# A change to a kernel

A Trainium2 kernel in raw Bass. Each change is traced through the code before it is run; then its result is given, and at the end why.

## The inputs

From the reference program:

~~~python
D_MODEL = 1024
BATCH = 1
SEQ = 4096
DEPTH = 1
DEC_BATCH = 8
DEC_SEQ = 8
PAST_LEN = 1024
PAGE_SIZE = 128
HEAD_DIM = 64
ROT_DIM = HEAD_DIM // 4
ROPE_THETA = 500000.0
EPS = 1e-6
A_HEADS = 6
A_KV_HEADS = 2
DILATED_PATTERNS = ((128, 1), (512, 4), (2048, 16))
WIN_MAX = max(w for w, _ in DILATED_PATTERNS)
B_HEADS = 6
B_KV_HEADS = 2
IDX_HEADS = 8
IDX_DIM = 64
TOPK_MAX = 256
Q_BLOCK = 128
C_HEADS = 4
MEM_LEN = 256
A_Q = A_HEADS * HEAD_DIM
A_KV = A_KV_HEADS * HEAD_DIM
B_Q = B_HEADS * HEAD_DIM
B_KV = B_KV_HEADS * HEAD_DIM
C_Q = C_HEADS * HEAD_DIM
MIX_WIDTH = A_Q + B_Q + C_Q
SPLIT_SIZES = (A_Q, A_KV, A_KV, A_Q, B_Q, B_KV, B_KV, IDX_HEADS * IDX_DIM, IDX_DIM, IDX_HEADS, B_Q, C_Q, C_Q)
SPLIT_POINTS = tuple(int(v) for v in np.cumsum(SPLIT_SIZES)[:-1])
IN_WIDTH = sum(SPLIT_SIZES)
kernel_name = 'hymba_dilated_dsa_memory_step'
_drawn_inputs = setup_inputs
def setup_inputs(seed: int = 0) -> dict:
    key = jax.random.key(seed)
    ks = jax.random.split(key, 20)
    f32 = jnp.float32
    n_pages = PAST_LEN // PAGE_SIZE
    n_phys = (DEC_BATCH * n_pages * 5) // 4
    lw = min(WIN_MAX, PAST_LEN)
    nrm = lambda k, shape, scale=1.0: jax.random.normal(k, shape, f32) * scale
    page_table = jax.random.permutation(ks[10], n_phys)[: DEC_BATCH * n_pages].reshape(DEC_BATCH, n_pages).astype(jnp.int32)
    return {
        'x_prompt': nrm(ks[0], (BATCH, SEQ, D_MODEL)),
        'x_sample': nrm(ks[1], (DEC_BATCH, DEC_SEQ, D_MODEL)),
        'mem_prompt': nrm(ks[2], (BATCH, MEM_LEN, D_MODEL)),
        'cache_win_k': nrm(ks[3], (DEPTH, DEC_BATCH, lw, A_KV_HEADS, HEAD_DIM)),
        'cache_win_v': nrm(ks[4], (DEPTH, DEC_BATCH, lw, A_KV_HEADS, HEAD_DIM)),
        'cache_dsa_k': nrm(ks[5], (DEPTH, n_phys, PAGE_SIZE, B_KV_HEADS, HEAD_DIM)),
        'cache_dsa_v': nrm(ks[6], (DEPTH, n_phys, PAGE_SIZE, B_KV_HEADS, HEAD_DIM)),
        'cache_idx_k': nrm(ks[7], (DEPTH, n_phys, PAGE_SIZE, IDX_DIM)),
        'cache_mem_k': nrm(ks[8], (DEPTH, DEC_BATCH, MEM_LEN, C_HEADS, HEAD_DIM)),
        'cache_mem_v': nrm(ks[9], (DEPTH, DEC_BATCH, MEM_LEN, C_HEADS, HEAD_DIM)),
        'page_table': page_table,
        'g_in': 1.0 + nrm(ks[11], (DEPTH, D_MODEL), 0.01),
        'w_in': nrm(ks[12], (DEPTH, D_MODEL, IN_WIDTH), D_MODEL ** -0.5),
        'w_out': nrm(ks[13], (DEPTH, MIX_WIDTH, D_MODEL), MIX_WIDTH ** -0.5),
        'g_mem': 1.0 + nrm(ks[14], (DEPTH, D_MODEL), 0.01),
        'w_mem_kv': nrm(ks[15], (DEPTH, D_MODEL, 2 * C_Q), D_MODEL ** -0.5),
        'g_final': 1.0 + nrm(ks[16], (D_MODEL,), 0.01),
    }
def setup_inputs(seed=0):
    import zlib
    import numpy as np
    out = dict(_drawn_inputs(seed))
    spreads = {}
    factors = {'g_in': 5.516, 'g_mem': 5.765, 'g_final': 5.715}
    for name, (base, spread) in spreads.items():
        noise = np.random.default_rng([zlib.crc32(name.encode()), seed]).standard_normal(out[name].shape)
        drawn = base * np.exp(spread * noise) if base else spread * noise
        out[name] = __import__('jax').numpy.asarray(drawn.astype(out[name].dtype))
    for name, factor in factors.items():
        out[name] = (out[name] * factor).astype(out[name].dtype)
    return out
~~~

## The kernel

This version passes the check below. Parts that the changes do not touch are left out, as marked.

~~~python
import math
from contextlib import ExitStack
import numpy as np
import concourse.bass as bass
from concourse import mybir
F32 = mybir.dt.float32
BF16 = mybir.dt.bfloat16
U16 = mybir.dt.uint16
I32 = mybir.dt.int32
ALU = mybir.AluOpType
ACT = mybir.ActivationFunctionType
AX = mybir.AxisListType
P = 128
D = 1024
SEQ = 4096
NT = SEQ // P
NSEQ = 8
TDEC = 8
NDEC = NSEQ * TDEC
# ... lines 20 to 22 left out
HD = 64
MEM = 256
EPS = 1e-6
TOPK = 256
KD = D // P
SCALE = HD ** -0.5
IDX_SCALE = HD ** -0.5 * 8 ** -0.5
NEG = -1.0e30
# ... lines 31 to 127 stand in the diff
        def sb(name, shape, dt=F32):
            return ctx.enter_context(nc.sbuf_tensor("t_" + name, shape, dt))
        def sem(name):
            return ctx.enter_context(nc.semaphore("t_" + name))
        w = sb("w", [P, KD, ZW])
        g = sb("g", [P, KD])
        ident = sb("ident", [P, P])
        rope = sb("rope", [P, NT + 1, 2 * ROT])
        x = sb("x", [P, 2, D])
        junk = sb("junk", [P, D])
        ssq, ms, sd, rstd = (sb(n, [P, 2]) for n in ("ssq", "ms", "sd", "rstd"))
        xT = sb("xT", [P, 2, KD, P])
        z = sb("z", [P, 2, ZW])
        turned_a = sb("turned_a", [P, 25, ROT])
        turned_b = sb("turned_b", [P, 25, ROT])
# ... lines 143 to 152 stand in the diff
        x_turned, xT_ready, z_ready, z_out = (sem(n) for n in ("x_turned", "xT_ready", "z_ready", "z_out"))
        rope_step, roped, pairs_packed, z_turned, qT_ready = (
            sem(n) for n in ("rope_step", "roped", "pairs_packed", "z_turned", "qT_ready"))
        gated = sem("gated")
# ... lines 157 to 162 stand in the diff
            both = z[:, p, a:a + 2 * (b - a)].rearrange("q (s r) -> q s r", s=2)[:, :, 0:n * HD]
# ... lines 164 to 173 stand in the diff
                at = bass.ts(t, P)
                zz = z[0:rows, p, :]
                pieces = []
                if sample:
                    pieces += [(outs["win_k_s"], AK, 128), (outs["win_v_s"], AV, 128), (outs["dsa_k_s"], BK, 128),
                               (outs["dsa_v_s"], BV, 128), (outs["idx_k_s"], IK, 64)]
                else:
                    pieces += [(scr["akv"][at, :], AK, 256), (outs["dsa_k"][at, :], BK, 128),
                               (outs["dsa_v"][at, :], BV, 128), (outs["idx_k"][at, :], IK, 64)]
                sp.dma_start(scr["iw"][at, :], z[:, p, IW:IW + 8]).then_inc(z_stored[p], 16)
                for dst, c, n in pieces:
                    sp.dma_start(dst, zz[:, c:c + n]).then_inc(z_stored[p], 16)
                sp.wait_ge(qT_ready, 4 * (2 * u + p + 1))
                sp.dma_start(scr["qkT"][bass.ts(t, P), :], qT[:, p, :]).then_inc(qT_stored[p], 16)
# ... lines 188 to 216 stand in the diff
            sp.wait_ge(z_stored[1], 16 * 8 * NLAST)
        @block.scalar
        def _(act):
            def square(u, p):
                act.wait_ge(x_in[p], 16 * (u + 1))
                act.activation(junk[:, :], x[:, p, :], ACT.Square, accum_out=ssq[:, p:p + 1]).then_inc(squared, 1)
# ... lines 223 to 241 stand in the diff
            def pack(u, p):
                act.wait_ge(roped, 2 * u + p + 1)
                for i, a in ((0, AQ), (3, BQ)):
                    src = z[:, p, a:a + 6 * HD].rearrange("q (s h d) -> q h s d", s=2, h=3)
                    dst = packed[:, p, i:i + 3, :].rearrange("q h (s d) -> q h s d", s=2)
                    act.activation(dst, src, ACT.Copy).then_inc(pairs_packed, 1)
# ... lines 248 to 274 stand in the diff
                dve.wait_ge(squared, 2 * u + p + 1)
                dve.tensor_scalar(ms[:, p:p + 1], ssq[:, p:p + 1], 1.0 / D, EPS, ALU.mult, ALU.add)\
                    .then_inc(mean_done, 1)
# ... lines 278 to 292 stand in the diff
                    n = 16 if pair else 9
                    v = heads(p, AQ, 8, BQ) if pair else heads(p, IQ, 9)
                    ta, tb = turned_a[:, part:part + n, :], turned_b[:, part:part + n, :]
                    if pair:
# ... lines 297 to 306 left out
                    last = dve.tensor_tensor(cut(tb, 8, 16), cut(v, 0, 8), trig(24, 32), ALU.mult)
# ... lines 308 to 312 left out
                dve.tensor_scalar(z[:, p, IW:IW + 8], z[:, p, IW:IW + 8], IDX_SCALE, None, ALU.mult)\
                    .then_inc(roped, 1)
            def qT_out(u, p, start=False):
                for i in range(4):
                    n = 4 if i < 3 else T_N - 12
                    dve.wait_ge(z_turned, 4 * (2 * u + p) + i + 1)
                    if i == 0 and not start:
# ... lines 320 to 352 stand in the diff
                pe.wait_ge(x_in[p], 16 * (u + 1))
                for k in range(KD):
                    if k % 4 == 0 and not start:
                        pe.wait_ge(xT_ready, 2 * (2 * u + p) + k // 4 - 1)
# ... lines 357 to 398 stand in the diff
    def __init__(self, unit, pair, blocks, kind, last):
        self.unit, self.pair, self.blocks, self.kind, self.last = unit, pair, blocks, kind, last
class Unit:
    def __init__(self, kind, which, r, n):
        self.kind, self.which, self.r, self.n = kind, which, r, n
# ... lines 404 to 406 left out
def attend_window(nc, ins, outs, scr):
    units = [Unit("A", which, r, n) for which, d in enumerate(DILATIONS)
             for n in range(SEQ // (P * d)) for r in range(d)]
    units += [Unit("C", 0, 0, t) for t in range(NT)]
    items = [(u, i) for u, U in enumerate(units) for i in range(U.pairs)]
# ... lines 412 to 415 left out
    GROUPS = NT // 8
    FILL = 12
    with ExitStack() as ctx:
        def sb(name, shape, dt=F32):
            return ctx.enter_context(nc.sbuf_tensor("w_" + name, shape, dt))
        def sem(name):
            return ctx.enter_context(nc.semaphore("w_" + name))
        akT, aq, cq = sb("akT", [P, SEQ]), sb("aq", [P, 3, SEQ]), sb("cq", [P, 2, SEQ])
        v = [sb(f"v{d}", [P, NT, P]) for d in DILATIONS]
        ckT, cv = sb("ckT", [P, 2, MEM]), sb("cv", [P, 2, MEM])
        ident, band, none = sb("ident", [P, P]), sb("band", [P, 2 * P]), sb("none", [P, 2 * P])
        S = sb("S", [P, 4, 2, 2 * P])
        PT = sb("PT", [P, 2, 4, P])
        o = sb("o", [P, 3, PW])
        linv = sb("linv", [P, 2, 4])
        SC = [[ctx.enter_context(nc.psum_tensor(f"w_SC{a}{s}", [P, 2 * P], F32)) for s in range(2)]
              for a in range(2)]
        TP = [ctx.enter_context(nc.psum_tensor(f"w_TP{i}", [P, 4, P], F32)) for i in range(2)]
        OP = [ctx.enter_context(nc.psum_tensor(f"w_OP{i}", [P, 8, HD], F32)) for i in range(2)]
        const_in, c_in = sem("const_in"), sem("c_in")
# ... lines 436 to 440 left out
        stored = [sem(f"stored{i}") for i in range(3)]
        block = ctx.enter_context(nc.Block())
        def bank(k, s):
            return SC[k % 2][s][:, :]
        @block.sync
        def _(sp):
            qkT = scr["qkT"]
            sp.dma_start(ident[:, :], ins["ident"]).then_inc(const_in, 16)
            sp.dma_start(band[:, :], ins["band"]).then_inc(const_in, 16)
# ... lines 450 to 466 left out
            sp.dma_start(ckT[:, :, :], scr["mem_kT"].rearrange("p (h n) -> p h n", h=2)).then_inc(c_in, 16)
            sp.dma_start(cv[:, :, :], outs["mem_v"].rearrange("(t p) c -> p t c", p=P)).then_inc(c_in, 16)
# ... lines 469 to 473 left out
        def _(pool):
            pool.memset(none[:, :], 0.0).then_inc(zeroed, 1)
            for u, U in enumerate(units):
                pool.wait_ge(o_out, u + 1)
                if U.kind == "A":
                    d = DILATIONS[U.which]
                    rows = scr["part"][U.which * SEQ:(U.which + 1) * SEQ, :].rearrange("(n p r) c -> n r p c", p=P, r=d)
                    pool.dma_start(rows[U.n, U.r, :, :], o[:, u % 3, :]).then_inc(stored[u % 3], 16)
                else:
                    pool.dma_start(scr["o"][U.n * P:(U.n + 1) * P, 768:1024], o[:, u % 3, 0:4 * HD])\
                        .then_inc(stored[u % 3], 16)
            for i in range(3):
                pool.wait_ge(stored[i], 16 * len(range(i, NU, 3)))
        @block.tensor
        def _(pe):
# ... lines 489 to 516 left out
            def turn(k):
# ... lines 518 to 522 left out
                for b in U.blocks:
                    for s in range(2):
                        mm = pe.transpose(TP[k % 2][:, 2 * b + s, :], S[:, k % 4, s, b * P:(b + 1) * P], ident[:, :])
                mm.then_inc(p_turned, 1)
            def values(k):
# ... lines 528 to 532 left out
                for s in range(2):
                    for b in U.blocks:
# ... lines 535 to 541 left out
                        mm = pe.matmul(OP[u % 2][:, h, :], PT[:, k % 2, 2 * b + s, :], val,
                                       start=(b == U.blocks[0]), stop=(b == 1))
                mm.then_inc(pv_done, 1)
# ... lines 545 to 550 left out
            pe.wait_ge(const_in, 32)
# ... lines 552 to 562 left out
        def _(dve):
            def bias(k):
# ... lines 565 to 567 left out
                if i == 0 and u >= 3:
                    dve.wait_ge(stored[u % 3], 16 * (u // 3))
# ... lines 570 to 598 left out
        def _(act):
# ... lines 600 to 609 left out
            def out(u):
# ... lines 611 to 615 left out
                else:
                    act.wait_ge(inverted, u - (NU - NT) + 1)
                    for h in range(4):
                        mm = act.activation(o[:, u % 3, h * HD:(h + 1) * HD], OP[u % 2][:, h, :], ACT.Copy,
                                            scale=linv[:, u % 2, h:h + 1])
# ... lines 621 to 634 left out
ZS, ZP, ZC, CN, CN_JUNK = 45, 49, 53, 61, 65
# ... lines 636 to 639 left out
def attend_sparse(nc, ins, outs, scr):
# ... lines 641 to 717 left out
    with ExitStack() as ctx:
        def sb(name, shape, dt=F32):
            return ctx.enter_context(nc.sbuf_tensor("p_" + name, shape, dt))
        def sem(name):
            return ctx.enter_context(nc.semaphore("p_" + name))
        ikT, bkT, bv = sb("ikT", [P, SEQ]), sb("bkT", [P, SEQ]), sb("bv", [P, NT, P])
        ident, causal = sb("ident", [P, P]), sb("causal", [P, P])
        iq, iw = sb("iq", [P, 2, 8, P]), sb("iw", [P, 2, 8])
        bq = sb("bq", [P, 2, HEADS, P])
        S = sb("S", [P, 3, SEQ])
# ... lines 728 to 736 left out
        PT = sb("PT", [P, 2, 4, P])
# ... lines 738 to 749 left out
        TP = [ctx.enter_context(nc.psum_tensor(f"p_TP{i}", [P, 4, P], F32)) for i in range(2)]
        OP = [ctx.enter_context(nc.psum_tensor(f"p_OP{i}", [P, 512], F32)) for i in range(2)]
        const_in, cleared, passed = sem("const_in"), sem("cleared"), sem("passed")
# ... lines 753 to 756 left out
        stored = [sem(f"stored{p}") for p in range(2)]
# ... lines 758 to 761 left out
        step, stats, asked, told, picked = (sem(n) for n in ("step", "stats", "asked", "told", "picked"))
        block = ctx.enter_context(nc.Block())
        @block.gpsimd
        def _(pool):
            pool.memset(bq[:, :, :, :], 0.0).then_inc(cleared, 1)
# ... lines 767 to 798 left out
            def store(t):
                sp.wait_ge(o_out, HEADS * (t + 1))
                sp.dma_start(scr["o"][t * P:(t + 1) * P, 384:768], o[:, t % 2, :]).then_inc(stored[t % 2], 16)
# ... lines 802 to 836 left out
            def bank(r):
                if r >= 4:
                    kind, count = ring_users[r - 4]
                    pe.wait_ge({"B": s_biased, "I": relu_done, "U": told}[kind], count)
                return SC[r % 4]
# ... lines 842 to 1218 left out
        def sb(name, shape, dt=F32):
            return ctx.enter_context(nc.sbuf_tensor("d_" + name, shape, dt))
        def sem(name):
            return ctx.enter_context(nc.semaphore("d_" + name))
# ... lines 1223 to 1230 left out
        ident = sb("ident", [P, P])
# ... lines 1232 to 1257 left out
        step, bias_ready, stored = (sem(n) for n in ("step", "bias_ready", "stored"))
        IDX_IN, SMALL_IN = 16 * 13, 16 * 8
        block = ctx.enter_context(nc.Block())
        @block.gpsimd
        def _(pool):
            for tile in (qa, qb):
                pool.memset(tile[:, :, :], 0.0).then_inc(zeroed, 1)
            pool.memset(qc[:, :, :, :], 0.0).then_inc(zeroed, 1)
            pool.memset(vnew[:, :, :, :], 0.0).then_inc(zeroed, 1)
            pool.memset(S[:, :, KEYS:PAST + P], 0.0).then_inc(zeroed, 1)
# ... lines 1268 to 1274 left out
            def store(kind, row, column, head):
                at = {"A": 0, "B": 384, "C": 768}[kind] + head * HD
                sp.dma_start(scr["o"][SEQ:SEQ + R, at:at + HD].rearrange("(n t) d -> t n d", t=TDEC),
                             o[kind][row:row + TDEC, :, column:column + HD]).then_inc(stored, 16)
# ... lines 1279 to 1606 left out
def project_out(nc, ins, outs, scr):
    NLAST = NT // 2
    with ExitStack() as ctx:
        def sb(name, shape, dt=F32):
            return ctx.enter_context(nc.sbuf_tensor("f_" + name, shape, dt))
        def sem(name):
            return ctx.enter_context(nc.semaphore("f_" + name))
        w = sb("w", [P, KD, D])
        gf = sb("gf", [P, D])
        ident = sb("ident", [P, P])
# ... lines 1617 to 1620 left out
        junk = sb("junk", [P, D])
        ssq, ms, sd, rstd = (sb(n, [P, 2]) for n in ("ssq", "ms", "sd", "rstd"))
        tp = [ctx.enter_context(nc.psum_tensor(f"f_tp{i}", [P, 512], F32)) for i in range(2)]
        zp = [ctx.enter_context(nc.psum_tensor(f"f_zp{i}", [P, 512], F32)) for i in range(4)]
        const_in = sem("const_in")
        og_in = [sem(f"og_in{p}") for p in range(2)]
        x_in = [sem(f"x_in{p}") for p in range(2)]
        stored = [sem(f"stored{p}") for p in range(2)]
        shared, weighed, summed = sem("shared"), sem("weighed"), sem("summed")
        mixed, turned, mixT_ready, z_ready, h_ready, norm_act, norm_dve, y_ready = (
            sem(n) for n in ("mixed", "turned", "mixT_ready", "z_ready", "h_ready", "norm_act", "norm_dve",
                             "y_ready"))
        block = ctx.enter_context(nc.Block())
# ... lines 1634 to 1641 left out
        def _(sp):
            def load(u, p, start):
                last = isinstance(u, int) and u == NLAST
                rows, n = (slice(SEQ, SEQ + NDEC), NDEC) if last else (bass.ts(2 * u + p, P), P)
                if not start:
                    sp.wait_ge(turned, 4 * u + 2 * p - 2)
                if last:
                    sp.dma_start(o[0:n, p, :], scr["o"][rows, :]).then_inc(og_in[p], 16)
                else:
                    sp.dma_start(part[:, p, :, :], scr["part"].rearrange("(w t) c -> t w c", w=len(DILATIONS))[rows, :, :])\
                        .then_inc(og_in[p], 16)
                    sp.dma_start(o[:, p, 384:D], scr["o"][rows, 384:D]).then_inc(og_in[p], 16)
                sp.dma_start(gate[0:n, p, :], scr["gate"][rows, :]).then_inc(og_in[p], 16)
                if not start:
                    sp.wait_ge(h_ready, 4 * u + 2 * p - 2)
                src = ins["x_sample"] if last else ins["x_prompt"][rows, :]
                sp.dma_start(x[0:n, p, :], src).then_inc(x_in[p], 16)
# ... lines 1659 to 1669 left out
        def _(pool):
            def store(u, p, start):
                last = isinstance(u, int) and u == NLAST
                pool.wait_ge(y_ready, 2 * u + p + 1)
                if last:
                    pool.dma_start(outs["y_s"], y[0:NDEC, p, :]).then_inc(stored[p], 16)
                else:
                    pool.dma_start(outs["y_p"][bass.ts(2 * u + p, P), :], y[:, p, :]).then_inc(stored[p], 16)
            run(pool, store)
            pool.wait_ge(stored[0], 16 * (NLAST + 1))
            pool.wait_ge(stored[1], 16 * NLAST)
        @block.vector
        def _(dve):
            def combine(u, p):
# ... lines 1684 to 1698 left out
                for d in range(len(DILATIONS)):
                    last = dve.tensor_tensor(out[:, d, :, :], out[:, d, :, :],
# ... lines 1701 to 1714 left out
            def copy(u, p, start):
                for i in range(2):
                    dve.wait_ge(turned, 4 * u + 2 * p + i + 1)
                    if not start and i == 0:
                        dve.wait_ge(z_ready, 4 * u + 2 * p - 2)
                    dve.tensor_copy(mixT[:, p, i * 512:(i + 1) * 512], tp[i][:, :]).then_inc(mixT_ready, 1)
            def residual(u, p, start):
                dve.wait_ge(x_in[p], 16 * (u + 1))
                for i in range(2):
                    dve.wait_ge(z_ready, 4 * u + 2 * p + i + 1)
# ... lines 1725 to 1728 left out
            def norm(u, p):
# ... lines 1730 to 1733 left out
                dve.reciprocal(rstd[:, p:p + 1], sd[:, p:p + 1]).then_inc(norm_dve, 1)
                dve.wait_ge(norm_act, 6 * u + 3 * p + 3)
                dve.tensor_tensor(y[:, p, :], y[:, p, :], gf[:, :], ALU.mult).then_inc(y_ready, 1)
            dve.wait_ge(const_in, 16 * (KD + 2))
# ... lines 1738 to 1767 left out
        def _(act):
            def norm(u, p, start):
                act.wait_ge(h_ready, 4 * u + 2 * p + 2)
                act.activation(junk[:, :], h[:, p, :], ACT.Square, accum_out=ssq[:, p:p + 1]).then_inc(norm_act, 1)
                act.wait_ge(norm_dve, 4 * u + 2 * p + 1)
                act.activation(sd[:, p:p + 1], ms[:, p:p + 1], ACT.Sqrt).then_inc(norm_act, 1)
                if not start:
                    act.wait_ge(stored[p], 16 * u)
                act.wait_ge(norm_dve, 4 * u + 2 * p + 2)
                act.activation(y[:, p, :], h[:, p, :], ACT.Copy, scale=rstd[:, p:p + 1]).then_inc(norm_act, 1)
# ... lines 1778 to 1798 left out
        def _(pe):
            def turn(u, p, start):
                pe.wait_ge(mixed, 2 * u + p + 1)
                for k in range(KD):
                    if k % 4 == 0 and not start:
                        pe.wait_ge(mixT_ready, 4 * u + 2 * p - 1 + k // 4)
                    mm = pe.transpose(tp[k // 4][:, k % 4 * P:(k % 4 + 1) * P], o[:, p, k * P:(k + 1) * P],
                                      ident[:, :])
                    if k % 4 == 3:
                        mm.then_inc(turned, 1)
            def product(u, p, start):
                pe.wait_ge(mixT_ready, 4 * u + 2 * p + 2)
                for i in range(2):
                    if not start:
                        pe.wait_ge(h_ready, 4 * u + 2 * p - 3 + i)
                    for k in range(KD):
                        mm = pe.matmul(zp[2 * p + i][:, :], mixT[:, p, k * P:(k + 1) * P],
                                       w[:, k, i * 512:(i + 1) * 512], start=(k == 0), stop=(k == KD - 1))
                    mm.then_inc(z_ready, 1)
            pe.wait_ge(const_in, 16 * (KD + 2))
# ... lines 1819 to 1837 left out
def shape_tables():
# ... lines 1839 to 1841 left out
    pos = np.concatenate([np.arange(SEQ), PAST + np.arange(NDEC) % TDEC, np.zeros(P - NDEC)]).astype(f)
    ang = pos[:, None] * inv[None, :]
    cos, sin = np.cos(ang).astype(f), np.sin(ang).astype(f)
    rope = np.concatenate([cos, cos, -sin, sin], axis=1).reshape(NT + 1, P, 2 * ROT).transpose(1, 0, 2)
# ... lines 1846 to 1851 left out
    u, t = np.concatenate([by_partition, PAST + np.arange(TDEC)])[None, :], (np.arange(NDEC) % TDEC)[:, None]
    window_s = weight(PAST + t - u)
    row = np.arange(NDEC)
    spread = (row[:, None, None] % TDEC == row % TDEC) & (row // TDEC == np.arange(NSEQ)[:, None])
    spread = np.broadcast_to(spread, (NDEC, NSEQ, NDEC)).reshape(NDEC, -1).astype(f)
    sel = (row[:, None] // TDEC == np.arange(NSEQ))[:, :, None] & (row[:, None] % TDEC == np.arange(48) % TDEC)[:, None, :]
    sel = sel.reshape(NDEC, -1).astype(f)
# ... lines 1859 to 1865 left out
    search = search.reshape(NT, P, 6).transpose(1, 0, 2).astype(f)
# ... lines 1867 to 1870 left out
    causal_s = np.where(np.arange(TDEC)[None, :] <= t, 0.0, NEG).astype(f)
    pow2 = np.tile(2.0 ** -np.arange(SLOW_ROUNDS + 1), (P, 1)).astype(f)
    ranks = np.tile(np.arange(1, 9), (P, 1)).astype(f)
    return {"ident": np.eye(P, dtype=f), "rope": rope, "window_s": window_s, "spread": spread, "sel": sel,
# ... lines 1875 to 1881 stand in the diff
    attend_sampled(nc, ins, outs, scr)
    project_out(nc, ins, outs, scr)
_OUTS = [("y_p", (SEQ, D)), ("y_s", (NDEC, D)),
         ("win_k", (2048, 128)), ("win_v", (2048, 128)), ("win_k_s", (NDEC, 128)), ("win_v_s", (NDEC, 128)),
         ("dsa_k", (SEQ, 128)), ("dsa_v", (SEQ, 128)), ("idx_k", (SEQ, HD)),
         ("dsa_k_s", (NDEC, 128)), ("dsa_v_s", (NDEC, 128)), ("idx_k_s", (NDEC, HD)),
         ("mem_k", (MEM, 256)), ("mem_v", (MEM, 256))]
_SHAPES = [(1, SEQ, D), (NSEQ, TDEC, D), (1, 1, 2048, 2, HD), (1, 1, 2048, 2, HD), (1, NSEQ, TDEC, 2, HD),
# ... lines 1890 to 1892 left out
def kernel(**inputs):
# ... lines 1894 to 1898 left out
    views = {
        "x_prompt": (SEQ, D), "x_sample": (NDEC, D), "mem_prompt": (MEM, D),
# ... lines 1901 to 1903 left out
        "page_table": (1, NSEQ * PAGES), "g_in": (D,), "w_in": (D, ZW), "w_out": (D, D), "g_mem": (D,),
        "w_mem_kv": (D, 512), "g_final": (1, D),
    }
    arrays, ins, outs, scr = {}, {}, {}, {}
    given = {name: _np.asarray(inputs[name]).reshape(shape) for name, shape in views.items()}
    given.update(shape_tables())
    for name, a in given.items():
        a = _np.ascontiguousarray(a)
        arrays[f"in_{name}"] = a
        ins[name] = nc.dram_tensor(f"in_{name}", a.shape, _mybir.dt.from_np(a.dtype), kind="ExternalInput").ap()
    for name, shape in _OUTS:
        outs[name] = nc.dram_tensor(f"out_{name}", shape, F32, kind="ExternalOutput").ap()
    for name, shape in SCRATCH.items():
        scr[name] = nc.dram_tensor(f"scr_{name}", shape, F32, kind="Internal").ap()
# ... lines 1918 to 1921 left out
~~~

## The check

Each version is built for the chip and then run in the instruction-level simulator with its race detector on. The run must end, and the outputs must be finite and agree with the reference within bounds. A version can fail by a data race, a semaphore race, a deadlock, NaN or inf, wrong values, a read of memory that it has not written, or a refusal by the build. The simulator fills memory that was never written with NaN and refuses most reads of bytes that still belong to an earlier tile.

## Change 1, to the kernel above

~~~diff
--- before.py
+++ after.py
@@ -31,97 +31,13 @@
 FAR = -3.0e38
 AQ, AK, AV, AG, BQ, BK, BV, IQ, IK, IW, BG, CQ, CG, ZW = (
     0, 384, 512, 640, 1024, 1408, 1536, 1664, 2176, 2240, 2248, 2632, 2888, 3144)
-ZCHUNKS = [(c, min(512, ZW - c)) for c in range(0, ZW, 512)]
+ZCHUNKS = [(c, min(456, ZW - c)) for c in range(0, ZW, 456)]
 NZ = len(ZCHUNKS)
 T_IQ, T_AQ, T_BQ, T_CQ, T_AK, T_BK, T_IK, T_N = 0, 4, 7, 10, 12, 13, 14, 15
 TW = T_N * P
 ROT = 16
 WINDOW = 2048
 PATTERNS = ((128, 1), (512, 4), (2048, 16))
-def project_memory(nc, ins, outs, scr):
-    with ExitStack() as ctx:
-        def sb(name, shape, dt=F32):
-            return ctx.enter_context(nc.sbuf_tensor("m_" + name, shape, dt))
-        def sem(name):
-            return ctx.enter_context(nc.semaphore("m_" + name))
-        w = sb("w", [P, KD, 512])
-        g = sb("g", [P, KD])
-        ident = sb("ident", [P, P])
-        x = sb("x", [P, 2, D])
-        junk = sb("junk", [P, 2, D])
-        ssq, ms, sd, rstd = (sb(n, [P, 2]) for n in ("ssq", "ms", "sd", "rstd"))
-        xT = sb("xT", [P, 2, KD, P])
-        z = sb("z", [P, 2, 512])
-        mT = sb("mT", [P, 2, 2, P])
-        tr = [ctx.enter_context(nc.psum_tensor(f"m_tr{i}", [P, 4, P], F32)) for i in range(4)]
-        zp = [ctx.enter_context(nc.psum_tensor(f"m_zp{i}", [P, 512], F32)) for i in range(2)]
-        kp = [ctx.enter_context(nc.psum_tensor(f"m_kp{i}", [P, 2, P], F32)) for i in range(2)]
-        loaded, w_scaled, squared, mean_done, rstd_done = (
-            sem(n) for n in ("loaded", "w_scaled", "squared", "mean_done", "rstd_done"))
-        x_turned, xT_ready, z_ready, z_done, k_turned, kT_ready, stored = (
-            sem(n) for n in ("x_turned", "xT_ready", "z_ready", "z_done", "k_turned", "kT_ready", "stored"))
-        block = ctx.enter_context(nc.Block())
-        @block.sync
-        def _(sp):
-            sp.dma_start(x[:, :, :], ins["mem_prompt"].rearrange("(t p) d -> p t d", p=P)).then_inc(loaded, 16)
-            sp.dma_start(ident[:, :], ins["ident"]).then_inc(loaded, 16)
-            sp.dma_start(w[:, :, :], ins["w_mem_kv"].rearrange("(k p) n -> p k n", p=P)).then_inc(loaded, 16)
-            sp.dma_start(g[:, :], ins["g_mem"].rearrange("(k p) -> p k", p=P),
-                         allow_slow_non_contiguous=True).then_inc(loaded, 16)
-            for t in range(2):
-                sp.wait_ge(z_done, t + 1)
-                sp.dma_start(outs["mem_k"][t * P:(t + 1) * P, :], z[:, t, 0:256]).then_inc(stored, 16)
-                sp.dma_start(outs["mem_v"][t * P:(t + 1) * P, :], z[:, t, 256:512]).then_inc(stored, 16)
-            sp.wait_ge(kT_ready, 2)
-            sp.dma_start(scr["mem_kT"], mT[:, :, :, :].rearrange("p h t n -> p (h t n)"))\
-                .then_inc(stored, 16)
-            sp.wait_ge(stored, 5 * 16)
-        @block.scalar
-        def _(act):
-            act.wait_ge(loaded, 64)
-            for t in range(2):
-                act.activation(junk[:, t, :], x[:, t, :], ACT.Square, accum_out=ssq[:, t:t + 1]).then_inc(squared, 1)
-            act.wait_ge(mean_done, 1)
-            act.activation(sd[:, :], ms[:, :], ACT.Sqrt).then_inc(squared, 1)
-            act.wait_ge(rstd_done, 1)
-            for t in range(2):
-                act.wait_ge(z_ready, t + 1)
-                act.activation(z[:, t, :], zp[t][:, :], ACT.Copy, scale=rstd[:, t:t + 1]).then_inc(z_done, 1)
-        @block.vector
-        def _(dve):
-            dve.wait_ge(loaded, 64)
-            for k in range(KD):
-                dve.tensor_scalar(w[:, k, :], w[:, k, :], g[:, k:k + 1], None, ALU.mult).then_inc(w_scaled, 1)
-            dve.wait_ge(squared, 2)
-            dve.tensor_scalar(ms[:, :], ssq[:, :], 1.0 / D, EPS, ALU.mult, ALU.add).then_inc(mean_done, 1)
-            dve.wait_ge(squared, 3)
-            dve.reciprocal(rstd[:, :], sd[:, :]).then_inc(rstd_done, 1)
-            for t in range(2):
-                for h in range(2):
-                    dve.wait_ge(x_turned, 2 * t + h + 1)
-                    dve.tensor_copy(xT[:, t, 4 * h:4 * h + 4, :], tr[2 * t + h][:, :, :]).then_inc(xT_ready, 1)
-            for t in range(2):
-                dve.wait_ge(k_turned, t + 1)
-                dve.tensor_copy(mT[:, :, t, :], kp[t][:, :, :]).then_inc(kT_ready, 1)
-        @block.tensor
-        def _(pe):
-            pe.wait_ge(loaded, 64)
-            for t in range(2):
-                for k in range(KD):
-                    mm = pe.transpose(tr[2 * t + k // 4][:, k % 4, :], x[:, t, k * P:(k + 1) * P], ident[:, :])
-                    if k % 4 == 3:
-                        mm.then_inc(x_turned, 1)
-            pe.wait_ge(w_scaled, KD)
-            for t in range(2):
-                pe.wait_ge(xT_ready, 2 * t + 2)
-                for k in range(KD):
-                    mm = pe.matmul(zp[t][:, :], xT[:, t, k, :], w[:, k, :], start=(k == 0), stop=(k == KD - 1))
-                mm.then_inc(z_ready, 1)
-            for t in range(2):
-                pe.wait_ge(z_done, t + 1)
-                for h in range(2):
-                    mm = pe.transpose(kp[t][:, h, :], z[:, t, h * P:(h + 1) * P], ident[:, :])
-                mm.then_inc(k_turned, 1)
 def project_tokens(nc, ins, outs, scr):
     NLAST = NT // 2
     with ExitStack() as ctx:
@@ -143,10 +59,16 @@
         cs = sb("cs", [P, 2, 2 * ROT])
         packed = sb("packed", [P, 2, 7, P])
         qT = sb("qT", [P, 2, TW])
+        mw, mg = sb("mw", [P, KD, 512]), sb("mg", [P, KD])
+        mz, mT = sb("mz", [P, 2, 512]), sb("mT", [P, 2, 2, P])
         xp = [ctx.enter_context(nc.psum_tensor(f"t_xp{i}", [P, 4, P], F32)) for i in range(2)]
         zp = [ctx.enter_context(nc.psum_tensor(f"t_zp{i}", [P, 512], F32)) for i in range(2)]
         tp = [ctx.enter_context(nc.psum_tensor(f"t_tp{i}", [P, 4, P], F32)) for i in range(2)]
-        const_in, w_in_s = sem("const_in"), sem("w_in")
+        kp = [ctx.enter_context(nc.psum_tensor(f"t_kp{i}", [P, 2, P], F32)) for i in range(2)]
+        const_in, rope_in = sem("const_in"), sem("rope_in")
+        w_in = [sem(f"w_in{c}") for c in range(NZ)]
+        mw_in, mw_scaled, k_turned, kT_ready, m_stored = (
+            sem(n) for n in ("mw_in", "mw_scaled", "k_turned", "kT_ready", "m_stored"))
         x_in = [sem(f"x_in{p}") for p in range(2)]
         cs_done, w_scaled, squared, mean_done, root_done, rstd_done = (
             sem(n) for n in ("cs_done", "w_scaled", "squared", "mean_done", "root_done", "rstd_done"))
@@ -157,6 +79,12 @@
         z_stored = [sem(f"z_stored{p}") for p in range(2)]
         qT_stored = [sem(f"qT_stored{p}") for p in range(2)]
         block = ctx.enter_context(nc.Block())
+        def first(u):
+            return isinstance(u, int) and u == 0
+        def products(u, p, c):
+            return 2 * c + p if first(u) else NZ * (2 * u + p) + c
+        def bank(u, p, c):
+            return zp[p] if first(u) else zp[(NZ * p + c) % 2]
         def heads(p, a, n, b=None):
             if b is None:
                 return z[:, p, a:a + n * HD].rearrange("q (h d) -> q h d", d=HD)[:, :, 0:ROT]
@@ -164,10 +92,13 @@
             return both.rearrange("q s (h d) -> q s h d", d=HD)[:, :, :, 0:ROT]
         @block.sync
         def _(sp):
-            def load(u, p, t, sample=False):
-                src = ins["x_sample"] if sample else ins["x_prompt"][bass.ts(t, P), :]
-                rows = NDEC if sample else P
-                sp.dma_start(x[0:rows, p, :], src).then_inc(x_in[p], 16)
+            def load(p, t):
+                if isinstance(t, str) and t == "sample":
+                    sp.dma_start(x[0:NDEC, p, :], ins["x_sample"]).then_inc(x_in[p], 16)
+                elif isinstance(t, str):
+                    sp.dma_start(x[:, p, :], ins["mem_prompt"][bass.ts(int(t[-1]), P), :]).then_inc(x_in[p], 16)
+                else:
+                    sp.dma_start(x[:, p, :], ins["x_prompt"][bass.ts(t, P), :]).then_inc(x_in[p], 16)
             def store(u, p, t, sample=False):
                 rows = NDEC if sample else P
                 sp.wait_ge(roped, 2 * u + p + 1)
@@ -188,29 +119,45 @@
                 sp.wait_ge(gated, 2 * u + p + 1)
                 for dst, c, n in ((0, AG, 384), (384, BG, 384), (768, CG, 256)):
                     sp.dma_start(scr["gate"][at, dst:dst + n], z[:, p, c:c + n]).then_inc(z_stored[p], 16)
+            def refill(u, p, ahead):
+                sp.wait_ge(x_turned, 4 * u + 2 * p + 2)
+                sp.wait_ge(squared, 2 * u + p + 1)
+                load(p, ahead)
             def step(u, p, t, ahead):
-                if ahead is not None:
-                    sp.wait_ge(x_turned, 4 * u + 2 * p + 2)
-                    sp.wait_ge(squared, 2 * u + p + 1)
-                    load(u, p, ahead, sample=isinstance(ahead, str))
+                refill(u, p, ahead)
                 store(u, p, t)
-            load(0, 0, 0)
-            load(0, 1, 1)
+            load(0, 0)
             sp.dma_start(ident[:, :], ins["ident"]).then_inc(const_in, 16)
             sp.dma_start(g[:, :], ins["g_in"].rearrange("(k p) -> p k", p=P),
                          allow_slow_non_contiguous=True).then_inc(const_in, 16)
-            sp.dma_start(rope[:, :, :], ins["rope"]).then_inc(const_in, 16)
-            for k in range(KD):
-                sp.dma_start(w[:, k, :], ins["w_in"][k * P:(k + 1) * P, :]).then_inc(w_in_s, 16)
-            step(0, 0, 0, 2)
-            step(0, 1, 1, 3)
+            load(1, 1)
+            for c, (a, n) in enumerate(ZCHUNKS):
+                sp.dma_start(w[:, :, a:a + n], ins["w_in"][:, a:a + n].rearrange("(k p) n -> p k n", p=P))\
+                    .then_inc(w_in[c], 16)
+            sp.dma_start(rope[:, :, :], ins["rope"]).then_inc(rope_in, 16)
+            refill(0, 0, 2)
+            refill(0, 1, 3)
+            sp.dma_start(mw[:, :, :], ins["w_mem_kv"].rearrange("(k p) n -> p k n", p=P)).then_inc(mw_in, 16)
+            sp.dma_start(mg[:, :], ins["g_mem"].rearrange("(k p) -> p k", p=P),
+                         allow_slow_non_contiguous=True).then_inc(mw_in, 16)
+            store(0, 0, 0)
+            store(0, 1, 1)
             with sp.Fori(1, NLAST - 1) as u:
                 step(u, 0, 2 * u, 2 * u + 2)
                 step(u, 1, 2 * u + 1, 2 * u + 3)
             u = NLAST - 1
             step(u, 0, 2 * u, "sample")
-            step(u, 1, 2 * u + 1, None)
+            step(u, 1, 2 * u + 1, "memory 0")
+            refill(NLAST, 0, "memory 1")
             store(NLAST, 0, NT, sample=True)
+            for t in range(2):
+                sp.wait_ge(z_out, NZ * (2 * NLAST + 1) + t + 1)
+                sp.dma_start(outs["mem_k"][t * P:(t + 1) * P, :], mz[:, t, 0:256]).then_inc(m_stored, 16)
+                sp.dma_start(outs["mem_v"][t * P:(t + 1) * P, :], mz[:, t, 256:512]).then_inc(m_stored, 16)
+            sp.wait_ge(kT_ready, 2)
+            sp.dma_start(scr["mem_kT"], mT[:, :, :, :].rearrange("p h t n -> p (h t n)"))\
+                .then_inc(m_stored, 16)
+            sp.wait_ge(m_stored, 5 * 16)
             for p in range(2):
                 sp.wait_ge(qT_stored[p], 16 * (NLAST + 1 - p))
             sp.wait_ge(z_stored[0], 16 * (8 * NLAST + 9))
@@ -223,19 +170,19 @@
             def root(u, p):
                 act.wait_ge(mean_done, 2 * u + p + 1)
                 act.activation(sd[:, p:p + 1], ms[:, p:p + 1], ACT.Sqrt).then_inc(root_done, 1)
-            def out_chunks(u, p, lo, hi, start):
+            def out_chunks(u, p, lo, hi):
                 for c in range(lo, hi):
                     a, n = ZCHUNKS[c]
-                    act.wait_ge(z_ready, NZ * (2 * u + p) + c + 1)
-                    if c == lo == 0:
+                    act.wait_ge(z_ready, products(u, p, c) + 1)
+                    if c == 0:
                         act.wait_ge(rstd_done, 2 * u + p + 1)
-                        if not start:
+                        if not first(u):
                             act.wait_ge(z_stored[p], 16 * 8 * u)
                             act.wait_ge(z_turned, 4 * (2 * u + p - 1))
-                    act.activation(z[:, p, a:a + n], zp[(NZ * p + c) % 2][:, 0:n], ACT.Copy,
+                    act.activation(z[:, p, a:a + n], bank(u, p, c)[:, 0:n], ACT.Copy,
                                    scale=rstd[:, p:p + 1]).then_inc(z_out, 1)
             def silu(u, p):
-                act.wait_ge(z_out, NZ * (2 * u + p + 1))
+                act.wait_ge(z_out, products(u, p, NZ - 1) + 1)
                 for a, n in ((AG, 384), (BG, 384), (CG, 256)):
                     last = act.activation(z[:, p, a:a + n], z[:, p, a:a + n], ACT.Silu)
                 last.then_inc(gated, 1)
@@ -248,27 +195,46 @@
                 for s in range(2):
                     act.activation(packed[:, p, 6, s * HD:(s + 1) * HD], z[:, p, IK:IK + HD], ACT.Copy)\
                         .then_inc(pairs_packed, 1)
-            def step(u, p, start=False, prev=None, ahead=None):
-                if ahead:
-                    square(*ahead)
-                out_chunks(u, p, 0, 2, start)
-                if prev:
-                    pack(*prev)
-                    silu(*prev)
-                out_chunks(u, p, 2, 4, start)
-                if ahead:
-                    root(*ahead)
-                out_chunks(u, p, 4, NZ, start)
+            def step(u, p, prev, ahead):
+                square(*ahead)
+                out_chunks(u, p, 0, 1)
+                pack(*prev)
+                out_chunks(u, p, 1, 2)
+                silu(*prev)
+                out_chunks(u, p, 2, 4)
+                root(*ahead)
+                out_chunks(u, p, 4, NZ)
+            def out_memory(t):
+                act.wait_ge(z_ready, NZ * (2 * NLAST + 1) + t + 1)
+                act.wait_ge(rstd_done, 2 * NLAST + t + 2)
+                act.activation(mz[:, t, :], zp[(t + 1) % 2][:, :], ACT.Copy, scale=rstd[:, 1 - t:2 - t]).then_inc(z_out, 1)
             square(0, 0)
-            root(0, 0)
-            step(0, 0, start=True, ahead=(0, 1))
-            step(0, 1, start=True, prev=(0, 0), ahead=(1, 0))
-            with act.Fori(1, NLAST) as u:
+            act.wait_ge(squared, 1)
+            square(0, 1)
+            for p in range(2):
+                root(0, p)
+            for c in range(NZ):
+                out_chunks(0, 0, c, c + 1)
+                if c == 3:
+                    square(1, 0)
+                if c == 5:
+                    root(1, 0)
+                if c == NZ - 1:
+                    pack(0, 0)
+                    silu(0, 0)
+                out_chunks(0, 1, c, c + 1)
+            step(1, 0, prev=(0, 1), ahead=(1, 1))
+            step(1, 1, prev=(1, 0), ahead=(2, 0))
+            with act.Fori(2, NLAST) as u:
                 step(u, 0, prev=(u - 1, 1), ahead=(u, 1))
                 step(u, 1, prev=(u, 0), ahead=(u + 1, 0))
-            step(NLAST, 0, prev=(NLAST - 1, 1))
+            step(NLAST, 0, prev=(NLAST - 1, 1), ahead=(NLAST, 1))
+            square(NLAST + 1, 0)
             pack(NLAST, 0)
+            root(NLAST + 1, 0)
+            out_memory(0)
             silu(NLAST, 0)
+            out_memory(1)
         @block.vector
         def _(dve):
             def mean(u, p):
@@ -278,15 +244,15 @@
             def recip(u, p):
                 dve.wait_ge(root_done, 2 * u + p + 1)
                 dve.reciprocal(rstd[:, p:p + 1], sd[:, p:p + 1]).then_inc(rstd_done, 1)
-            def x_out(u, p, start=False):
+            def x_out(u, p, start=False, after=None):
                 for h in range(2):
                     dve.wait_ge(x_turned, 2 * (2 * u + p) + h + 1)
                     if h == 0 and not start:
-                        dve.wait_ge(z_ready, NZ * (2 * u + p - 1))
+                        dve.wait_ge(z_ready, after if after else NZ * (2 * u + p - 1))
                     dve.tensor_copy(xT[:, p, 4 * h:4 * h + 4, :], xp[h][:, :, :]).then_inc(xT_ready, 1)
             def rotate(u, p, t):
-                dve.wait_ge(z_out, NZ * (2 * u + p + 1))
-                dve.wait_ge(const_in, 48)
+                dve.wait_ge(z_out, products(u, p, NZ - 1) + 1)
+                dve.wait_ge(rope_in, 16)
                 dve.tensor_copy(cs[:, p, :], rope[:, bass.ds(t, 1), :]).then_inc(cs_done, 1)
                 dve.wait_ge(cs_done, 2 * u + p + 1)
                 for pair, part in ((True, 0), (False, 16)):
@@ -320,33 +286,47 @@
                         dve.wait_ge(qT_stored[p], 16 * u)
                     dve.tensor_copy(qT[:, p, i * 512:i * 512 + n * P],
                                     tp[i % 2][:, 0:n, :].rearrange("q a b -> q (a b)")).then_inc(qT_ready, 1)
-            def step(prev=None, prev_t=None, ahead=None, start=False, x_start=False):
-                if prev:
-                    rotate(*prev, prev_t)
-                if ahead:
-                    mean(*ahead)
-                if prev:
-                    qT_out(*prev, start=start)
-                if ahead:
-                    recip(*ahead)
-                    x_out(*ahead, start=x_start)
-            dve.wait_ge(const_in, 48)
-            mean(0, 0)
-            recip(0, 0)
+            def step(prev, prev_t, ahead, start=False):
+                rotate(*prev, prev_t)
+                mean(*ahead)
+                qT_out(*prev, start=start)
+                recip(*ahead)
+                x_out(*ahead)
+            def scale_w(c):
+                a, n = ZCHUNKS[c]
+                dve.wait_ge(w_in[c], 16)
+                for k in range(KD):
+                    dve.tensor_scalar(w[:, k, a:a + n], w[:, k, a:a + n], g[:, k:k + 1], None, ALU.mult)\
+                        .then_inc(w_scaled, 1)
             x_out(0, 0, start=True)
-            dve.wait_ge(w_in_s, 16 * KD)
+            dve.wait_ge(const_in, 32)
+            scale_w(0)
+            x_out(0, 1, start=True)
+            for p in range(2):
+                mean(0, p)
+            for p in range(2):
+                recip(0, p)
+            for c in range(1, NZ):
+                scale_w(c)
+            mean(1, 0)
+            rotate(0, 0, 0)
+            recip(1, 0)
+            x_out(1, 0, after=products(0, 0, NZ - 1) + 1)
+            qT_out(0, 0, start=True)
+            step(prev=(0, 1), prev_t=1, ahead=(1, 1), start=True)
+            dve.wait_ge(mw_in, 32)
             for k in range(KD):
-                dve.tensor_scalar(w[:, k, :], w[:, k, :], g[:, k:k + 1], None, ALU.mult).then_inc(w_scaled, 1)
-            step(ahead=(0, 1), x_start=True)
-            step(prev=(0, 0), prev_t=0, ahead=(1, 0), start=True)
-            step(prev=(0, 1), prev_t=1, ahead=(1, 1), start=True)
+                dve.tensor_scalar(mw[:, k, :], mw[:, k, :], mg[:, k:k + 1], None, ALU.mult).then_inc(mw_scaled, 1)
             with dve.Fori(1, NLAST - 1) as u:
                 step(prev=(u, 0), prev_t=2 * u, ahead=(u + 1, 0))
                 step(prev=(u, 1), prev_t=2 * u + 1, ahead=(u + 1, 1))
             u = NLAST - 1
             step(prev=(u, 0), prev_t=2 * u, ahead=(u + 1, 0))
-            step(prev=(u, 1), prev_t=2 * u + 1)
-            step(prev=(NLAST, 0), prev_t=NT)
+            step(prev=(u, 1), prev_t=2 * u + 1, ahead=(u + 1, 1))
+            step(prev=(NLAST, 0), prev_t=NT, ahead=(NLAST + 1, 0))
+            for t in range(2):
+                dve.wait_ge(k_turned, t + 1)
+                dve.tensor_copy(mT[:, :, t, :], kp[t][:, :, :]).then_inc(kT_ready, 1)
         @block.tensor
         def _(pe):
             def turn_x(u, p, start=False):
@@ -357,42 +337,81 @@
                     mm = pe.transpose(xp[k // 4][:, k % 4, :], x[:, p, k * P:(k + 1) * P], ident[:, :])
                     if k % 4 == 3:
                         mm.then_inc(x_turned, 1)
-            def turn_z(u, p, start=False):
-                pe.wait_ge(roped, 2 * u + p + 1)
-                pe.wait_ge(pairs_packed, 4 * (2 * u + p + 1))
+            def turn_z(u, p, lo, hi, start=False):
+                if lo == 0:
+                    pe.wait_ge(roped, 2 * u + p + 1)
+                    pe.wait_ge(pairs_packed, 4 * (2 * u + p + 1))
                 cols = [z[:, p, IQ + P * i:IQ + P * (i + 1)] for i in range(4)]
                 cols += [packed[:, p, i, :] for i in range(6)]
                 cols += [z[:, p, CQ + P * i:CQ + P * (i + 1)] for i in range(2)]
                 cols += [z[:, p, AK:AK + P], z[:, p, BK:BK + P], packed[:, p, 6, :]]
-                for i, c in enumerate(cols):
+                for i, c in list(enumerate(cols))[4 * lo:4 * hi]:
                     if i % 4 == 0 and not (start and i < 8):
                         pe.wait_ge(qT_ready, 4 * (2 * u + p) + i // 4 - 1)
                     mm = pe.transpose(tp[i // 4 % 2][:, i % 4, :], c, ident[:, :])
                     if i % 4 == 3 or i == T_N - 1:
                         mm.then_inc(z_turned, 1)
-            def tile(u, p, prev=None, ahead=None, start=False, prev_start=False):
+            def chunk(u, p, c):
+                a, n = ZCHUNKS[c]
+                i = products(u, p, c)
+                if not (first(u) and c == 0):
+                    pe.wait_ge(z_out, i - 1)
+                for k in range(KD):
+                    mm = pe.matmul(bank(u, p, c)[:, 0:n], xT[:, p, k, :], w[:, k, a:a + n], start=(k == 0), stop=(k == KD - 1))
+                mm.then_inc(z_ready, 1)
+            def tile(u, p, prev, ahead):
                 pe.wait_ge(xT_ready, 2 * (2 * u + p) + 2)
-                for c, (a, n) in enumerate(ZCHUNKS):
-                    if c == 2 and prev:
-                        turn_z(*prev, start=prev_start)
-                    if c == 5 and ahead:
+                for c in range(NZ):
+                    if c == 2:
+                        turn_z(*prev, 0, 2)
+                    if c == 3:
+                        turn_z(*prev, 2, 4)
+                    if c == 5:
                         turn_x(*ahead)
-                    if not (start and c < 2):
-                        pe.wait_ge(z_out, NZ * (2 * u + p) + c - 1)
-                    for k in range(KD):
-                        mm = pe.matmul(zp[(NZ * p + c) % 2][:, 0:n], xT[:, p, k, :], w[:, k, a:a + n],
-                                       start=(k == 0), stop=(k == KD - 1))
-                    mm.then_inc(z_ready, 1)
-            pe.wait_ge(const_in, 48)
+                    chunk(u, p, c)
+            def memory(t):
+                pe.wait_ge(xT_ready, 2 * (2 * NLAST + 1 + t) + 2)
+                pe.wait_ge(z_out, NZ * (2 * NLAST + 1) + t - 1)
+                for k in range(KD):
+                    mm = pe.matmul(zp[(t + 1) % 2][:, :], xT[:, 1 - t, k, :], mw[:, k, :], start=(k == 0), stop=(k == KD - 1))
+                mm.then_inc(z_ready, 1)
+            pe.wait_ge(const_in, 32)
             turn_x(0, 0, start=True)
-            pe.wait_ge(w_scaled, KD)
-            tile(0, 0, ahead=(0, 1), start=True)
-            tile(0, 1, prev=(0, 0), ahead=(1, 0), prev_start=True)
-            with pe.Fori(1, NLAST) as u:
+            turn_x(0, 1)
+            for c in range(NZ):
+                pe.wait_ge(w_scaled, KD * (c + 1))
+                for p in range(2):
+                    if c == 0:
+                        pe.wait_ge(xT_ready, 2 * p + 2)
+                    chunk(0, p, c)
+                if c == 4:
+                    turn_x(1, 0)
+            pe.wait_ge(xT_ready, 6)
+            for c in range(NZ):
+                if c == 1:
+                    turn_z(0, 0, 0, 4, start=True)
+                if c == 3:
+                    turn_z(0, 1, 0, 2)
+                if c == 4:
+                    turn_z(0, 1, 2, 4)
+                if c == 5:
+                    turn_x(1, 1)
+                chunk(1, 0, c)
+            tile(1, 1, prev=(1, 0), ahead=(2, 0))
+            with pe.Fori(2, NLAST) as u:
                 tile(u, 0, prev=(u - 1, 1), ahead=(u, 1))
                 tile(u, 1, prev=(u, 0), ahead=(u + 1, 0))
-            tile(NLAST, 0, prev=(NLAST - 1, 1))
-            turn_z(NLAST, 0)
+            tile(NLAST, 0, prev=(NLAST - 1, 1), ahead=(NLAST, 1))
+            pe.wait_ge(mw_scaled, KD)
+            memory(0)
+            turn_x(NLAST + 1, 0)
+            turn_z(NLAST, 0, 0, 4)
+            memory(1)
+            for t in range(2):
+                pe.wait_ge(z_out, NZ * (2 * NLAST + 1) + t + 1)
+                for h in range(2):
+                    mm = pe.transpose(kp[t][:, h, :], mz[:, t, h * P:(h + 1) * P], ident[:, :])
+                mm.then_inc(k_turned, 1)
 DILATIONS = (1, 4, 16)
 PW = 6 * HD + 12
 class Item:
@@ -1875,7 +1894,6 @@
             "causal": causal, "causal_s": causal_s, "pow2": pow2, "ranks": ranks, "band": band,
             "search": search, "signs": signs, "ties": ties}
 def build(nc, ins, outs, scr):
-    project_memory(nc, ins, outs, scr)
     project_tokens(nc, ins, outs, scr)
     attend_window(nc, ins, outs, scr)
     attend_sparse(nc, ins, outs, scr)
~~~

### Trace

1. The diff, hunk by hunk.
 - `ZCHUNKS`: width 512 becomes 456. `project_memory` is removed.
 - Allocations: SBUF `mw, mg, mz, mT`; PSUM `kp` x2; semaphores `rope_in`, `w_in[c]`, `mw_in`, `mw_scaled`, `k_turned`, `kT_ready`, `m_stored`. New helpers `first`, `products`, `bank`.
 - sync: `load(p, t)`, `refill`, w loaded by column chunk, memory rows through `x`, stores from `mz`/`mT`.
 - scalar: tiles 0 and 1 interleaved, pack and silu moved, `out_memory`.
 - vector: `scale_w` by chunk, new opening order, `mw` scaling, tail copies from `kp`.
 - tensor: `turn_z` split by `lo, hi`, `chunk`, new opening, `memory`, final transposes.
 - `build` drops the `project_memory` call.

2. Chunks. 3144 = 6*456 + 408, so NZ = 7 and the last chunk starts at 2736. Each fits a 2 KiB bank. `memory` writes 512 fp32, exactly one bank.

3. Space.
 - Old tensors: w 100608, g 32, ident 512, rope 4224, x 8192, junk 4096, statistics 32, xT 8192, z 25152, turned 3200, cs 256, packed 7168, qT 15360. Sum: 177024.
 - New tensors: 16384+32+4096+2048 = 22560. Total 199584 bytes, against about 208 KiB (212992) usable on trn2 in the Trainium skill's SBUF page. It fits.
 - PSUM: xp, zp, tp, kp, two each, at most 8 banks even with `kp` on whole banks.

4. Do the bank counts hold when tiles 0 and 1 interleave?
 - For unit 0, `products` = 2c+p and the bank is `zp[p]`, parity of i. For later units i = 14u+7p+c and the bank is `(7p+c)%2`, again parity of i.
 - `pe.wait_ge(z_out, i - 1)` means product i-2 has been evacuated. Seam: (0,0,6) is i=12 in zp[0], (0,1,6) is i=13 in zp[1], chunk(1,0,0) is i=14 in zp[0] and waits 13. Chunk(1,0,1), i=15, waits 14.
 - Scalar evacuates in the same order, `out_chunks(0, 0, c, c + 1)` then `out_chunks(0, 1, c, c + 1)`. Closed.

5. Opening inputs.
 - `const_in` now has two DMAs and both waits are 32; rope has its own semaphore, waited by `dve.wait_ge(rope_in, 16)`.
 - `scale_w(c)` waits `w_in[c]` 16 and adds 8, and PE waits `KD * (c + 1)`. xT: `xT_ready` 2 for tile 0, 4 for tile 1.
 - turn_x(0,1) waits xT_ready 1 and 2 before reusing xp[0] and xp[1]. turn_x(1,0) waits 3 and 4, the copies of tile 1.

6. Is `junk` or a statistic overwritten early?
 - square(0,1) is preceded by `act.wait_ge(squared, 1)`. square(1,0) follows root(0,1), whose mean_done 2 implies squared 2.
 - mean(1,0) writes ms column 0 after recip(0,0) waited root_done 1, so the Sqrt has read it.
 - recip(1,0) overwrites rstd column 0 while tile 0 might still use it? rotate(0,0) precedes it and waits z_out 13, the thirteenth increment, which is (0,0,6). For rstd column 1, rotate(0,1) waits 14. Closed.

7. Is xT[:,0] overwritten before tile 0's products finish? x_out(1,0) waits `after` = products(0,0,6)+1 = 13 on z_ready, the last product of tile 0. x_out(1,1) waits 7*2 = 14, the last of tile 1.

8. Does the opening deadlock?
 - Scalar at c=3 needs x_in[0] 32. Sync's `refill(0, 0, 2)` needs only x_turned 2 and squared 1.
 - Scalar at c=5 needs mean_done 3: vector reaches mean(1,0) after the scales, with squared 3 given at c=3.
 - pack(0,0) needs roped 1: rotate(0,0) needs z_out 13, issued just before that pack. PE then needs xT_ready 6: recip(1,0) has root_done 3 and z_ready is 13.
 - PE does chunk(1,0,0), then turn_z(0,0): roped 1, pairs_packed 4, qT_ready 1 and 2 for groups 2 and 3. Vector is in qT_out(0,0). This frees z_turned 4 and qT_ready 4.
 - Scalar out(1,0,0) waits z_stored[0] 128: iw 1 + pieces 4 + gates 3 = 8 DMAs, store(0,0,0), with gated 1 already given. Closed.

9. Next turn: PE turn_z(0,1,0,2) before chunk 3 needs pairs_packed 8. pack(0,1) follows out(1,0,0) and needs roped 2, which rotate(0,1) gives after qT_out(0,0). Its tp waits are qT_ready 3 and 4, the groups that last used tp[0] and tp[1]. root(1,1) needs only chunks through 3; vector's qT_out(0,1) gets z_turned 8 before chunk 4. No cycle. Stores of (0,1) need gated 2 from silu after out(1,0,1), then `refill(1,0,4)` supplies square(2,0).

10. Middle trip, u=5. out(5,0,0) waits z_stored 640 and z_turned 36, tile (4,0) turned. turn_z for tile (5,0) waits qT_ready 39 and 40, then 41 and 42; x_out(6,0) waits z_ready 77, the last product of (5,0). `packed` is rewritten after the same z_turned wait. Splitting silu from pack leaves the order intact: its columns AG, BG, CG are not rotated, and it waits z_out for its whole tile.

11. Loads at the end. x[0] receives 16 prompt tiles, sample (17th), memory 1 (18th); x[1] receives 16, then memory 0 (17th). turn_x(16,1) wants 272 on x_in[1] and turn_x(17,0) wants 288 on x_in[0]. `refill(NLAST, 0, "memory 1")` waits x_turned 66 and squared 33, the sample tile's.

12. Memory products.
 - memory(0): xT[:,1], xT_ready 68, zp[1], z_out 230. The last zp[1] user is i=229, count 230. memory(1): xT[:,0], xT_ready 70, zp[0], z_out 231, after i=230.
 - out_memory waits z_ready 232 and 233 and rstd_done 34 and 35, using rstd columns 1 and 0: recip(16,1) and recip(17,0). x_out(17,0) waits z_ready 231, so the sample's products no longer read xT[:,0].

13. Tail deadlock? Scalar: square(17,0), pack(16,0), root(17,0). PE: memory(0), turn_x(17,0), turn_z(16,0), memory(1). Vector: rotate(16,0), mean(17,0), qT_out(16,0), recip(17,0), x_out(17,0). qT_out needs turn_z, which needs roped 33 and pairs_packed 132, both earlier. recip needs root_done 35 after mean_done 35. memory(1) needs x_out last. Silu(16,0) follows out_memory(0), so the sample store gets gated 33. No cycle.

14. Memory outputs. `mw_in` 32 precedes vector's scaling, `mw_scaled` 8 precedes PE. z_out 232/233 orders both the mz DMAs and the kp transposes. `m_stored` gets four mz DMAs plus mem_kT = 80, as waited. The z_stored[0] total 16*(8*16+9) fits the sample's 9 DMAs.
 If the two 1 KiB `kp` tensors shared a bank, PE writing kp[1] could meet vector reading kp[0]. The removed block declared and used them in the same way, with z_done waits of the same form, and `w_SC` has 1 KiB halves too. The placement rule of `psum_tensor` is not printed, so this remains a small doubt.

15. DMA legality: `w[:, :, a:a+n]` keeps the partition in dim 0 with 1824-byte contiguous runs, 8 per partition, far below the descriptor limit. `rotate`'s inner `rope_step` lines are left out, but the tile order they count is unchanged.

16. Forecast: no fault found. The riskiest new access is recip(1,0) overwriting rstd column 0 inside the interleaved opening, closed by `dve.wait_ge(z_out, products(u, p, NZ - 1) + 1)` in rotate. The version should pass.

Verdict before the run: it passes the check (chance of passing: 90 in 100).

### Result

The version passed the check. It also gave the right result on a Trainium2 chip.

## Why change 1 passed

A near version failed with a semaphore race:

~~~text
SemaphoreRace: DVE (I-598) waits for semaphore $102 t_w_in >= 16, which can be met by SP (I-56) (incremented it to 16) and also by SP (I-62) (incremented it to 112): on hardware the wait may pass after either.
~~~

From that version to this one (the hunks that bear on the fault; 4 others are left out):

~~~diff
--- before.py
+++ after.py
@@ -66,5 +66,6 @@
         tp = [ctx.enter_context(nc.psum_tensor(f"t_tp{i}", [P, 4, P], F32)) for i in range(2)]
         kp = [ctx.enter_context(nc.psum_tensor(f"t_kp{i}", [P, 2, P], F32)) for i in range(2)]
-        const_in, rope_in, w_in_s = sem("const_in"), sem("rope_in"), sem("w_in")
+        const_in, rope_in = sem("const_in"), sem("rope_in")
+        w_in = [sem(f"w_in{c}") for c in range(NZ)]
         mw_in, mw_scaled, k_turned, kT_ready, m_stored = (
             sem(n) for n in ("mw_in", "mw_scaled", "k_turned", "kT_ready", "m_stored"))
@@ -129,7 +132,7 @@
                          allow_slow_non_contiguous=True).then_inc(const_in, 16)
             load(1, 1)
-            for a, n in ZCHUNKS:
+            for c, (a, n) in enumerate(ZCHUNKS):
                 sp.dma_start(w[:, :, a:a + n], ins["w_in"][:, a:a + n].rearrange("(k p) n -> p k n", p=P))\
-                    .then_inc(w_in_s, 16)
+                    .then_inc(w_in[c], 16)
             sp.dma_start(rope[:, :, :], ins["rope"]).then_inc(rope_in, 16)
             refill(0, 0, 2)
@@ -292,5 +295,5 @@
             def scale_w(c):
                 a, n = ZCHUNKS[c]
-                dve.wait_ge(w_in_s, 16 * (c + 1))
+                dve.wait_ge(w_in[c], 16)
                 for k in range(KD):
                     dve.tensor_scalar(w[:, k, a:a + n], w[:, k, a:a + n], g[:, k:k + 1], None, ALU.mult)\
~~~

The easiest place to break is the chunked load of `w`. Seven DMAs are in flight together, and `scale_w(c)` starts after only its own chunk. The near version put all seven on one semaphore and waited `16 * (c + 1)`. Its message says the wait of 16 can be met by SP I-56 (to 16) or by SP I-62 (to 112). Since 112 = 7 * 16, the latter is likely the last chunk's DMA. The message shows the order of increments is not guaranteed, so 16 does not name chunk 0.

The Trainium skill's DMA page gives the chip's rule: completion is not FIFO per issuing engine, and in-flight DMAs sharing a semaphore can fill each other's count. Here `.then_inc(w_in[c], 16)` and `dve.wait_ge(w_in[c], 16)` give each chunk its own full count. `const_in`, with two DMAs and every wait at its total of 32, and `mw_in` likewise, are safe by the same rule.

The other added risk, `recip(1, 0)` overwriting `rstd` column 0, is held by `rotate(0, 0, 0)` before it, which waits `z_out` 13. The near message does not concern that pair.

The trace in hindsight. The forecast was right. Step 5 decided it, matching `w_in[c]` 16 with one DMA per chunk, though it never said why one shared count would fail. Step 6 recounts correctly: z_out 13 covers chunk (0,0,6). Step 15 is false in "1824-byte contiguous runs": the seventh chunk has 408 columns, so its runs are 1632 bytes; nothing turned on it. Step 14 left the placement of the two `kp` tensors open; the pass settles that the checker reports no conflict, and the chip run gave the right result, without showing the placement. Step 15 rested on left-out `rope_step` lines.

To carry over. When one load is split into several in-flight DMAs with a partial wait for each piece, check that each piece has its own semaphore; a shared one is safe only when every increment that a wait does not count is ordered after that wait or after the increments it counted, as when every wait is for the full total.
